# A change to a kernel

A Trainium2 kernel in raw Bass. Each change is traced through the code before it is run; then its result is given, and at the end why.

## The inputs

From the reference program:

~~~python
D_MODEL = 1024
BATCH = 1
SEQ = 256
DEPTH = 1
CHUNK = 64
D_CONV = D_MODEL
CONV_WIDTH = 31
D_SGU = D_MODEL
SGU_BLOCK = 128
SGU_GROUPS = 8
SGU_GROUP_DIM = D_SGU // SGU_GROUPS
D_IN = 2 * D_CONV + 2 * D_SGU + 2 * D_MODEL
SPLITS = (D_CONV, 2 * D_CONV, 2 * D_CONV + 2 * D_SGU, 2 * D_CONV + 2 * D_SGU + D_MODEL)
N_EXPERTS = 32
TOP_K = 4
D_EXPERT = D_MODEL
SWIGLU_LIMIT = 7.0
SWIGLU_ALPHA = 1.702
MOE_BLOCK = 128
LN_EPS = 1e-5
DEEPNORM_ALPHA = float((2 * DEPTH) ** 0.25)
DEEPNORM_BETA = float((8 * DEPTH) ** -0.25)
DEPTH_2 = 2
N_MIXERS = 2
N_POOL_LAYERS = (DEPTH_2 + 1) // 2
N_GDN_LAYERS = DEPTH_2 // 2
PLE_DIM = 256
D_FF = 4 * D_MODEL
POOL_WINDOWS = (2, 4, 8, 16)
N_POOL_GROUPS = len(POOL_WINDOWS)
POOL_GROUP = D_MODEL // N_POOL_GROUPS
GDN_HEADS = 8
GDN_HEAD_DIM = 128
GDN_KEY_DIM = GDN_HEADS * GDN_HEAD_DIM
GDN_VAL_DIM = GDN_HEADS * GDN_HEAD_DIM
GDN_CONV_DIM = 2 * GDN_KEY_DIM + GDN_VAL_DIM
CONV_WIDTH_2 = 4
RMS_EPS = 1e-6
L2_EPS = 1e-6
def setup_inputs(seed=0):
    out = dict(first_inputs(seed))
    for name, value in second_inputs(seed + 1).items():
        if name != "x":
            out[name + "_2"] = value
    return out
def setup_inputs(seed=0):
    import zlib
    import numpy as np
    out = dict(_drawn_inputs(seed))
    spreads = {}
    factors = {'b_mod': 4.473,
     'b_in': 8.0,
     'conv_b': 8.0,
     'ln_a_g': 8.0,
     'ln_a_b': 33.121,
     'b_a': 23.851,
     'ln_v_g': 8.0,
     'ln_v_b': 38.342,
     'b_s': 7.676,
     'b_b': 25.721,
     'b_out': 8.0,
     'b_router': 22.125,
     'b_gu': 8.0,
     'b_dn': 8.0,
     'post2_b': 3.048,
     'pool_b_2': 4.198,
     'gdn_norm_w_2': 25.824,
     'ple_gate_b_2': 8.0}
    for name, (base, spread) in spreads.items():
        noise = np.random.default_rng([zlib.crc32(name.encode()), seed]).standard_normal(out[name].shape)
        drawn = base * np.exp(spread * noise) if base else spread * noise
        out[name] = __import__('jax').numpy.asarray(drawn.astype(out[name].dtype))
    for name, factor in factors.items():
        out[name] = (out[name] * factor).astype(out[name].dtype)
    return out
~~~

## The kernel

This version passes the check below. Parts that the changes do not touch are left out, as marked.

~~~python
from contextlib import ExitStack
import concourse.bass as bass
from concourse import mybir
F32 = mybir.dt.float32
F32R = mybir.dt.float32r
BF16 = mybir.dt.bfloat16
I32 = mybir.dt.int32
ALU = mybir.AluOpType
ACT = mybir.ActivationFunctionType
AX = mybir.AxisListType
P = 128
BANKS = 8
BANK = 512
UK = 4
RING = 10
# ... lines 16 to 29 left out
def build(nc, A, out):
    S, D = A["x"].shape[1], A["x"].shape[2]
    NT = S // P
    ND = D // P
    NH = D // BANK
    TAPS = A["conv_w"].shape[1]
    PADC = TAPS - 1
    NE = A["w_router"].shape[2]
# ... lines 38 to 46 left out
    GTAPS = A["gdn_conv_2"].shape[1]
# ... lines 48 to 50 left out
    with ctx:
        def sb(name, shape, dt=F32):
            return ctx.enter_context(nc.sbuf_tensor(name, shape, dt))
        def sem(name):
            return ctx.enter_context(nc.semaphore(name))
        ring_base = -(-nc.sbuf_base // 32) * 32
        ring = sb("ring", [P, RING, UK, BANK])
        ring_r = nc.alloc_sbuf_tensor_at("ring_r", [P, RING, UK, BANK], F32R, offset=ring_base)
        area_base = -(-nc.sbuf_base // 32) * 32
        area = sb("area", [P, 11 * 2048])
        area_r = nc.alloc_sbuf_tensor_at("area_r", [P, 11 * 2048], F32R, offset=area_base)
# ... lines 62 to 69 left out
        before = sb("before", [P, P])
# ... lines 71 to 101 left out
        def a(i, w=1):
            return area[:, i * 2048:(i + w) * 2048]
        def feat(i):
            return a(i).rearrange("p (m t) -> p m t", t=S)
# ... lines 106 to 109 left out
        def feat_r(i):
            return area_r[:, i * 2048:(i + 1) * 2048].rearrange("p (m t) -> p m t", t=S)
        def tok_r(i):
            return area_r[:, i * 2048:(i + 1) * 2048].rearrange("p (t d) -> p t d", d=D)
        x_tok = tok(0)
        X_HIGH, X_LOW = 1, 9
# ... lines 116 to 125 left out
        C = D // BANK
        stream = []
# ... lines 128 to 164 left out
        first_unit = {}
        for n, (name, _) in enumerate(stream):
            first_unit.setdefault(name, n)
        DN_ORDER = (0, 2, 1, 3)
        NGU, NU = ND, ND + len(DN_ORDER)
        TWICE = (4, 5, 6, 7)
        ONCE_SLOTS = {0: 0, 1: 1, 2: 2, 3: 3, 8: 4, 9: 5, 10: 6, 11: 7}
        TWICE_SLOTS = ((8, 9, 10, 11), (12, 13, 14, 15))
        slot_area = [ring[:, u, :, :].rearrange("p k n -> p (k n)") for u in range(RING)] + \
                    [a(9), a(10), a(5), a(8), a(1), a(4), a(6), a(7), norm_bc[:, :]]
# ... lines 175 to 192 stand in the diff
            return RING2 + 2 * (i % SPLITS), RING2 + 2 * (i % SPLITS) + 1
        pre_slot, pre_landed, pre_loads, held = {}, {}, [0] * len(slot_area), {}
        slot_freed, pair_freed = {}, {}
        for n in range(PRE):
            slot = PRE_SLOTS[stream[n][0]][n - first_unit[stream[n][0]]]
            pre_slot[n] = slot
# ... lines 199 to 205 stand in the diff
                for x in pair_slots(i):
                    held[x] = ("used", used_at[n])
            else:
                held[slot] = ("used", used_at[n])
        def expert_slot(j, u):
            return TWICE_SLOTS[j][TWICE.index(u)] if u in TWICE else ONCE_SLOTS[u]
        def expert_landed(g, j, u):
            earlier = pre_loads[expert_slot(j, u)]
            if u in TWICE:
                return g * 16 + 16 * (earlier + 1)
            return g * (16 * EG) + 16 * (earlier + j + 1)
        def use_order(e, u):
            return e * NU + u
# ... lines 219 to 225 stand in the diff
            return pre_slot[n] if n < PRE else (n - PRE) % RING2
        def landed_count(n):
            if n < PRE:
                return pre_landed[n]
            return 16 * (pre_loads[slot_of(n)] + NE + (n - PRE) // RING2 + 1)
        def unit_high(i):
            return ring_r[:, RING2 + 2 * (i % SPLITS), :, :]
        def unit_low(i):
            return ring_r[:, RING2 + 2 * (i % SPLITS) + 1, :, :]
        assert RING2 + 2 * SPLITS == RING
        def split_unit(eng, i, part):
            raw = ring[:, i % RING2, :, :]
            if part == "high":
                eng.wait_ge(w_full[i % RING2], landed_count(PRE + i))
                eng.wait_ge(w_used, PRE + NU * NE + max(i - SPLITS + 1, 0))
                nc.scalar.activation(unit_high(i), raw, ACT.Copy).then_inc(w_high, 1)
# ... lines 242 to 247 stand in the diff
            if part == "high":
# ... lines 249 to 258 stand in the diff
            def below(self, end):
                for i in range(self.next, end):
                    split_early(self.eng, i, self.part)
                self.next = max(self.next, end)
        class Splitter:
            def __init__(self, eng, part):
                self.eng, self.part, self.next = eng, part, 0
            def below(self, end):
                for i in range(self.next, min(end, len(stream) - PRE)):
                    split_unit(self.eng, i, self.part)
                self.next = max(self.next, end)
# ... lines 270 to 329 left out
        def G(name, i=0):
            return first_group[name] + i
        def bank(g):
            return banks[g % BANKS]
        used, at = {}, [0] * BANKS
# ... lines 335 to 349 left out
        def claim(pe, g):
            if used[g] > 1:
                pe.wait_ge(bank_free[g % BANKS], used[g] - 1)
        def full(eng, g):
            eng.wait_ge(bank_full[g % BANKS], used[g])
        def emptied(eng, g):
            eng.wait_ge(bank_free[g % BANKS], used[g])
        def fills(ins, g):
            ins.then_inc(bank_full[g % BANKS], 1)
        def empties(ins, g):
            ins.then_inc(bank_free[g % BANKS], 1)
        w_full = [sem(f"w_full{u}") for u in range(len(slot_area))]
        early_high, early_split = sem("early_high"), sem("early_split")
        h_high, h_low = sem("h_high"), sem("h_low")
        w_used = sem("w_used")
# ... lines 365 to 378 left out
        late_in = sem("late_in")
# ... lines 380 to 386 left out
        wsT_ready = sem("wsT_ready")
        mod1_ready = sem("mod1_ready")
        hid_ready = sem("hid_ready")
        mod2_ready = sem("mod2_ready")
# ... lines 391 to 397 stand in the diff
        moe_pe, moe_dve, moe_act = sem("moe_pe"), sem("moe_dve"), sem("moe_act")
        over_pe, over_dve, over_act = sem("over_pe"), sem("over_dve"), sem("over_act")
        diag_ready = sem("diag_ready")
        scaled = sem("scaled")
# ... lines 402 to 430 left out
        def col(name, i):
            return cols[:, COL[name] + i:COL[name] + i + 1]
# ... lines 433 to 454 left out
        H = [dict(kb=pads[:, 0], kbg=pads[:, 1], kT=half(6, 0), kbT=half(6, 1), qT=half(7, 0), DT=half(7, 1),
# ... lines 456 to 474 left out
        spread_T = w7[:, 512:768]
        pad_end = apad[:, :, :].rearrange("p m t -> p (m t)")[:, len(WINDOWS) * 3 * P:]
        xg_o = pad_end[:, 0:512].rearrange("p (d s) -> p d s", s=BLK)
# ... lines 478 to 486 stand in the diff
        s_ = {n: sm[:, i, :, :] for i, n in enumerate(
            ("b", "al", "abs", "sp", "gl", "beta", "g", "last", "eg", "kd", "ssq", "ssk", "sso", "ea", "t0"))}
        class Steps:
# ... lines 490 to 495 left out
            def did(self, eng, where, step, pairs_ago=0):
                g, j, b = where
                if isinstance(b, int):
                    base = self.base + self.first[j] - pairs_ago * self.per
                    eng.wait_ge(self.sem, g * self.per + (base + self.main[j][step]))
                else:
                    _, blocks = b
                    eng.wait_ge(self.over_sem, blocks * self.over_len + self.over[step])
            def started(self, eng, where, less=0):
                g, j, _ = where
                eng.wait_ge(self.sem, g * self.per + (self.base + self.first[j] - less))
# ... lines 507 to 537 left out
        def _(sp):
            def load(n):
                s = slot_of(n)
                if n >= PRE + RING2:
                    sp.wait_ge(w_split, n - PRE - RING2 + 1)
                elif n >= PRE:
                    sp.wait_ge(w_used, PRE + NU * (NE - 1) + s + 1)
                else:
# ... lines 546 to 553 stand in the diff
                sp.dma_start(dst, stream[n][1]).then_inc(w_full[s], 16)
            def expert_source(u, e):
                w = A["w_gu"] if u < NGU else A["w_dn"]
                w = w[0, e:e + 1, :, :]
# ... lines 558 to 562 left out
            for v in (A["b_a"][0], A["b_b"][0], A["b_out"][0]):
                sp.dma_start(packs[r:r + ND, 1, :], rows(v)).then_inc(packs_in, 16)
                r += ND
            cw = A["conv_w"][0].rearrange("j (m n) -> (j m) n", n=P)
            for dst, src in ((packs[0:96, 2, :], A["gdn_conv_2"][0].rearrange("j (m n) -> (j m) n", n=P)),
                             (packs[0:P, 3, :], cw[0:P, :]), (packs[0:PACK_ROWS[4], 4, :], cw[P:TAPS * ND, :])):
                sp.dma_start(dst, src).then_inc(packs_in, 16)
            for n in range(PRE):
                load(n)
                if n == first_unit["a_val_0"] + 1:
                    full(sp, G("mod1T"))
                    sp.dma_start(ws_raw, A["w_s"][0].rearrange("g i j -> i g j")).then_inc(ws_in, 16)
# ... lines 575 to 580 left out
                    sp.dma_start(router_bc[:, :], A["b_router"][0:1, :].to_broadcast([P, NE])).then_inc(rows_in, 16)
            for n, (e, u) in enumerate(load_order):
                s = expert_slot(e % EG, u)
                if n >= ER:
                    sp.wait_ge(w_used, PRE + use_order(e - (EG if u in TWICE else 1), u) + 1)
                elif s < RING + 2:
                    sp.wait_ge(w_used, held[s][1])
                elif s == RING + 2:
                    sp.wait_ge(w_used, PRE)
# ... lines 590 to 593 left out
                elif s == RING + 5:
                    sp.wait_ge(moe_pe, 3)
                    sp.wait_ge(moe_act, 2)
                sp.dma_start(slot_area[s], expert_source(u, e)).then_inc(w_full[s], 16)
            sp.wait_ge(w_used, PRE + NU * (NE - 1))
            sp.dma_start(p_tok[0], A["p_2"][0, 0].rearrange("(t p) c -> p t c", p=P)).then_inc(ple_in, 16)
            sp.dma_start(ple_proj[0], A["ple_proj_2"][0].rearrange("(k p) n -> p k n", p=P)).then_inc(ple_in, 16)
            for n in range(PRE, len(stream)):
                load(n)
            for t in range(NT):
                sp.wait_ge(x_ready, 4 * NT + t + 1)
                sp.dma_start(out[0, t * P:(t + 1) * P, :], x_tok[:, t, :]).then_inc(out_done, 16)
            sp.wait_ge(out_done, 16 * NT)
        @block.gpsimd
        def _(pool):
            n = [0]
            def link(ins):
                n[0] += 1
                ins.then_inc(pool_step, 1)
                pool.wait_ge(pool_step, n[0])
# ... lines 614 to 667 left out
            def load(*pairs):
                for dst, src in pairs:
                    late[0] += 16
                    pool.dma_start(dst, src).then_inc(late_in, 16)
                pool.wait_ge(late_in, late[0])
            pool.wait_ge(w_used, used_at[first_unit["mod2_3"] + 3])
            load_norm(0)
            norm_root()
            load_norm(1)
            norm_root()
            for e in range(4):
                emptied(pool, G("convT", e))
# ... lines 680 to 687 stand in the diff
            load_norm(2)
            inverse_root(rstd[:, 1:2])
            pool.wait_ge(conv_ready, 1)
            pool.wait_ge(bgu_ready, 1)
            full(pool, G("gates_bc", 3))
            for gi, w in enumerate(WINDOWS):
                near, far = window[:, gi, 0:2, :], window[:, gi, 2, :]
                link(nc.gpsimd.memset(window[:, gi, :, :], 1.0 / w))
# ... lines 696 to 711 left out
            pool.wait_ge(w_used, PRE + NU * (NE - 1))
            pool.dma_start(pool_scale_bc, A["pool_scale_2"][0:1, :].to_broadcast([P, D])).then_inc(pool_loads, 16)
            pool.wait_ge(moe_pe, PE.base + NE // EG * PE.per - (len(PE_MAIN) - 1 - PE_MAIN.index("next_gathered")))
            for dst, src in ((pool_w, A["pool_w_2"][0].rearrange("g (k p) d -> p g k d", p=P)),
                             (pool_b_bc, A["pool_b_2"][0].rearrange("(o g) d -> o (g d)", o=1).to_broadcast([P, D]))):
                pool.dma_start(dst, src).then_inc(pool_loads, 16)
# ... lines 718 to 746 left out
        def _(pe):
            mm = nc.tensor.matmul
            owed = [False]
            def settle(ins):
                if owed[0]:
                    ins.then_inc(w_used, 1)
# ... lines 753 to 762 left out
            def unit_ready(n):
                pe.wait_ge(w_full[slot_of(n)], landed_count(n))
                return slot_area[slot_of(n)].rearrange("p (k n) -> p k n", n=BANK)
            def feature_major(name, gname, xT, n_slab, first=0, unit0=0, x_there=lambda k: None):
                n0 = first_unit[name] + unit0
                for s in range(n_slab):
                    u = [unit_ready(n0 + 2 * s), unit_ready(n0 + 2 * s + 1)]
                    for q in range(2):
                        g = G(gname, 2 * (first + s) + q)
                        claim(pe, g)
                        for m in range(2):
                            for k in range(ND):
                                c = (2 * q + m) * P
                                if q == 0 and m == 0:
                                    x_there(k)
                                ins = mm(bank(g)[:, m * S:(m + 1) * S], u[k // UK][:, k % UK, c:c + P],
                                         xT[:, k, :], start=k == 0, stop=k == ND - 1)
                                settle(ins)
                                if q == 1 and m == 1 and k == UK - 1:
                                    ins.then_inc(w_used, 1)
                        fills(ins, g)
                    owed[0] = True
            def half_slab(name, xT, s, q):
# ... lines 786 to 789 left out
                for m in range(2):
                    for k in range(ND):
# ... lines 792 to 795 left out
                        if q == 1 and m == 1 and k == UK - 1:
                            ins.then_inc(w_used, 1)
                fills(ins, g)
                owed[0] = q == 1
            def token_major(name, gname, lhs, n_slab, bias=None, first=0):
                n0 = first_unit[name]
                for s in range(n_slab):
                    u = [unit_ready(n0 + 2 * s), unit_ready(n0 + 2 * s + 1)]
                    for t in range(NT):
                        g = G(gname, NT * (first + s) + t)
                        claim(pe, g)
                        if bias is not None:
                            mm(bank(g)[:, :], ones[0:1, :], bias[0:1, BANK * (first + s):BANK * (first + s + 1)],
                               start=True, stop=False)
                        for k in range(ND):
                            ins = mm(bank(g)[:, :], lhs(k, t), u[k // UK][:, k % UK, :],
                                     start=k == 0 and bias is None, stop=k == ND - 1)
                            settle(ins)
                            if t == NT - 1 and k == UK - 1:
                                ins.then_inc(w_used, 1)
                        fills(ins, g)
                    owed[0] = True
            def late_unit(i):
                pe.wait_ge(w_split, i + 1)
# ... lines 820 to 826 stand in the diff
                mm(out_, a_[0], b_[1], start=False, stop=False)
                return mm(out_, a_[1], b_[0], start=False, stop=stop)
            def parts_of(xs, *at):
# ... lines 830 to 837 stand in the diff
                    x_half(h)
                    u = unit_parts(h)
                    for q in range(2):
                        if h == 0:
                            claim(pe, gs[q])
                        for m in range(2):
                            c = (2 * q + m) * P
                            for k in range(UK):
                                ins = three(bank(gs[q])[:, m * S:(m + 1) * S],
                                            parts_of(u, k, slice(c, c + P)),
                                            parts_of(xs, UK * h + k, slice(None)),
                                            h == 0 and m == 0 and k == 0, h == 1 and m == 1 and k == UK - 1)
                        if h == 1:
                            fills(ins, gs[q])
                    if h == 0:
                        ins.then_inc(w_used, 1)
                    else:
                        owed[0] = True
            def token_major_late(name, gname, lhs, n_slab, bias=None):
                for s in range(n_slab):
                    for h in range(2):
# ... lines 859 to 872 left out
                        if h == 0:
                            ins.then_inc(w_used, 1)
                    owed[0] = True
            xs = (feat_r(X_HIGH), feat_r(X_LOW))
            def x_parts(k, t):
                return parts_of(xs, k, slice(t * P, (t + 1) * P))
            def tokens_of(xT):
                return lambda k, t: xT[:, k, t * P:(t + 1) * P]
            def to_features(gname, src, ready, done):
                for t in range(NT):
                    pe.wait_ge(ready, done + t + 1)
# ... lines 884 to 894 left out
            def to_tokens(gname, src, wait=None):
# ... lines 896 to 911 left out
            def modulation_half(name, n0, r, kq):
# ... lines 913 to 915 left out
                for i in range(UK):
# ... lines 917 to 922 left out
                    if kt < ND - 1:
                        ins.then_inc(w_used, 1)
# ... lines 925 to 941 left out
            feature_major_early("a_gate_1", "a_gate", h_parts, 2, lambda h: pe.wait_ge(h_low, 2 + 2 * h))
# ... lines 943 to 963 left out
            for q in range(4):
# ... lines 965 to 972 left out
                fills(ins, g)
            feature_major("g_b_1", "g_b", hT, 1, first=1)
            for q in range(4):
                emptied(pe, G("mix", q))
            half_slab("w_b", feat(5), 0, 0)
            pe.wait_ge(conv_ready, 1)
            to_tokens("convT", feat(3))
            half_slab("w_b", feat(5), 0, 1)
# ... lines 981 to 989 stand in the diff
                claim(pe, g)
                for i in range(4):
                    ins = mm(bank(g)[:, i * P:(i + 1) * P], ones[:, :], gate_diag[:, 4 * q + i, :],
# ... lines 993 to 1000 stand in the diff
                pe.wait_ge(xn_ready, 2 * NT + t + 1)
                for hf in range(NH):
                    g = G("h2T", NH * t + hf)
                    claim(pe, g)
# ... lines 1005 to 1008 left out
                    fills(ins, g)
# ... lines 1010 to 1058 left out
            def gate_and_up(w, x, last):
                for kt in range(ND):
# ... lines 1061 to 1068 left out
                    elif last:
                        ins.then_inc(w_used, 1)
# ... lines 1071 to 1074 left out
            def activation_T(w, i, bk):
                DV.did(pe, w, f"act{i}")
                for j in range(2):
                    pairs = e_act[:, 2 * i * P:2 * (i + 1) * P].rearrange("p (f k) -> p k f", k=2)
# ... lines 1079 to 1087 left out
            def down(w, last):
                for n, v in enumerate(DN_ORDER):
# ... lines 1090 to 1098 left out
                    if last:
                        ins.then_inc(w_used, 1)
# ... lines 1101 to 1139 left out
            def last_block(w):
# ... lines 1141 to 1147 left out
                scatter(spread_T, y_blk).then_inc(w_used, 1)
# ... lines 1149 to 1158 left out
            pe.wait_ge(moe_act, AC.base + NE // EG * AC.per)
# ... lines 1160 to 1204 left out
            def tile_features(gname, t, done):
                pe.wait_ge(x_ready, done + t + 1)
# ... lines 1207 to 1209 left out
            def high_by_high(name, g, highs, h, t):
# ... lines 1211 to 1214 left out
                pe.wait_ge(x_high, highs + NH * t + hf + 1)
# ... lines 1216 to 1219 left out
            def with_lows(name, g, gname, h, t):
# ... lines 1221 to 1231 left out
                elif t == NT - 1:
                    ins.then_inc(w_used, 1)
            def ffn(i):
                gname = f"xT_{i}"
# ... lines 1236 to 1297 left out
            def z_half(s, h):
# ... lines 1299 to 1308 left out
                if h == 0:
                    ins.then_inc(w_used, 1)
# ... lines 1311 to 1314 left out
            pe.wait_ge(late_in, 128)
# ... lines 1316 to 1449 left out
            def out_part(n_unit, t):
# ... lines 1451 to 1461 left out
                if t == NT - 1 and h == 0:
                    ins.then_inc(w_used, 1)
# ... lines 1464 to 1478 left out
        def _(act):
            f = nc.scalar.activation
            n = [0]
            def link(ins):
                n[0] += 1
                ins.then_inc(act_step, 1)
                act.wait_ge(act_step, n[0])
            def load(dst, src, s):
                act.dma_start(dst, src).then_inc(s, 16)
# ... lines 1488 to 1497 left out
            early = EarlySplitter(act, "high")
# ... lines 1499 to 1501 left out
            def pairs(gname, fn, qs=range(4)):
                for q in qs:
                    g = G(gname, q)
                    full(act, g)
                    for m in range(2):
                        ins = fn(2 * q + m, bank(g)[:, m * S:(m + 1) * S])
                    empties(ins, g)
            act.wait_ge(mod1_ready, 1)
            for q in (0, 2):
                g = G("hT", q)
                full(act, g)
                for m in (2 * q, 2 * q + 1):
                    ins = f(feat(8)[:, m, :], bank(g)[:, m % 2 * S:(m % 2 + 1) * S], ACT.Identity,
                            bias=modc[:, m:m + 1], scale=sc1p[:, m:m + 1])
                empties(ins, g)
            for q in range(4):
                emptied(act, G("hT", q))
                f(feat_r(1)[:, 2 * q:2 * q + 2, :], feat(8)[:, 2 * q:2 * q + 2, :], ACT.Copy).then_inc(h_high, 1)
# ... lines 1520 to 1526 left out
            def sigmoid_b(m, ps):
# ... lines 1528 to 1545 left out
            early.below(8)
            gelu_v(1)
            modulation_row(1)
            early.below(11)
            pairs("u", gelu_u, (0, 1))
            early.below(13)
            pairs("u", gelu_u, (2, 3))
            early.below(15)
# ... lines 1554 to 1573 stand in the diff
            act.wait_ge(mod2_ready, 1)
            act.wait_ge(bgu_ready, 1)
            def scaled_features(t, hf):
                g = G("h2T", NH * t + hf)
                full(act, g)
                for m in range(4):
                    mi = 4 * hf + m
                    ins = f(feat(1)[:, mi, t * P:(t + 1) * P], bank(g)[:, m * P:(m + 1) * P], ACT.Identity,
                            bias=modc[:, 24 + mi:25 + mi], scale=sc2p[:, mi:mi + 1])
# ... lines 1583 to 1598 left out
            def act_block(w, st, y):
# ... lines 1600 to 1605 left out
                if isinstance(w[2], int):
                    act.wait_ge(w_used, w[0] * (EG * NU) + (PRE + (w[1] + 1) * NU))
# ... lines 1608 to 1610 left out
            f(bgu_parts, bgu_split, ACT.Copy).then_inc(moe_act, 1)
            act.wait_ge(moe_pe, 2)
            f(xg[1], banks[FIRST[1]][:, :].rearrange("p (d s) -> p d s", s=2 * BLK), ACT.Copy).then_inc(moe_act, 1)
# ... lines 1614 to 1640 left out
            def copy_high(gname, t):
                for hf in range(NH):
                    g = G(gname, NH * t + hf)
                    full(act, g)
                    f(feat_r(X_HIGH)[:, 4 * hf:4 * hf + 4, t * P:(t + 1) * P],
                      bank(g)[:, :].rearrange("p (m c) -> p m c", c=P), ACT.Copy).then_inc(x_high, 1)
# ... lines 1647 to 1685 left out
            def silu(s):
                act.wait_ge(conv4_ready, s + 1)
                f(sl[s % 2], sl[s % 2], ACT.Silu).then_inc(silu_ready, 1)
# ... lines 1689 to 1696 left out
            for s in range(6):
# ... lines 1698 to 1700 left out
                for q in range(2):
# ... lines 1702 to 1705 left out
                    for m in range(2):
                        ins = f(sl[s % 2][:, 2 * q + m, :], bank(g)[:, m * S:(m + 1) * S], ACT.Copy,
                                scale=col("gdn_conv", (GTAPS - 1) * 3 * ND + 4 * s + 2 * q + m))
# ... lines 1709 to 1717 left out
            f(s_["sp"], s_["abs"], ACT.Ln, bias=1.0).then_inc(gdn_act, 1)
# ... lines 1719 to 1758 left out
            def o_high(n_):
                for q in range(2):
                    g = G(f"oT.{n_}", q)
                    full(act, g)
                    f(tok_r(4)[:, n_, q * BANK:(q + 1) * BANK], bank(g)[:, :], ACT.Copy).then_inc(x_high, 1)
# ... lines 1764 to 1807 left out
        def _(dve):
            v = nc.vector
            n = [0]
            def link(ins):
                n[0] += 1
                ins.then_inc(dve_step, 1)
                dve.wait_ge(dve_step, n[0])
# ... lines 1815 to 1835 left out
            def normalise(dst, src, ready):
                moments()
                root_there()
                for t in range(NT):
                    v.tensor_scalar(dst[:, t, :], src[:, t, :], mv[:, t, 0:1], rstd[:, t:t + 1],
                                    ALU.subtract, ALU.mult).then_inc(ready, 1)
            norm = [0]
            def layer_norm(x, ready=None, after=lambda t: None):
# ... lines 1844 to 1846 left out
                for t in range(NT):
                    n[0] += 1
                    v.scalar_tensor_tensor(x[:, t, :], x[:, t, :], mv[:, t, 0:1], gain_bc[:, :],
                                           ALU.subtract, ALU.mult).then_inc(dve_step, 1)
# ... lines 1851 to 1895 left out
            early = EarlySplitter(dve, "low")
# ... lines 1897 to 1905 left out
            for q in range(4):
                dve.wait_ge(h_high, q + 1)
                v.tensor_tensor(feat_r(2)[:, 2 * q:2 * q + 2, :], feat(8)[:, 2 * q:2 * q + 2, :],
                                feat_r(1)[:, 2 * q:2 * q + 2, :], ALU.subtract).then_inc(h_low, 1)
# ... lines 1910 to 1926 left out
            def taps(c, j):
                for i in range(4):
                    m, done = 4 * c + i, 4 * (TAPS * c + j) + i
# ... lines 1930 to 1932 left out
                    else:
                        dve.wait_ge(conv_step, done - 3)
# ... lines 1935 to 1982 left out
            def weigh(nm, i, q):
                emptied(dve, G("g_b" if nm == "w_b" else "g_a", q))
                g = G(nm, q)
                full(dve, g)
                for m in range(2):
                    mi = 2 * q + m
                    ins = v.scalar_tensor_tensor(feat(i)[:, mi, :], bank(g)[:, m * S:(m + 1) * S],
                                                 col("b_b" if nm == "w_b" else "b_a", mi), feat(i)[:, mi, :],
                                                 ALU.add, ALU.mult)
# ... lines 1992 to 2003 stand in the diff
                v.tensor_scalar(gate_diag[:, m, :], ident[:, :], modc[:, c:c + 1], None, ALU.mult)\
# ... lines 2005 to 2031 stand in the diff
            link(v.memset(place[:, :, :], -1.0))
            link(v.memset(gate_of[:, :, :], 0.0))
            dve.wait_ge(b_out_in, 16)
            for q in range(2):
                emptied(dve, G("gates_bc", q))
# ... lines 2037 to 2043 left out
            highs = [0]
            def low_part(g, dst, high):
                highs[0] += 1
                dve.wait_ge(x_high, highs[0])
# ... lines 2048 to 2050 left out
            def x_low(gname, t):
                for hf in range(NH):
                    ms, ts = slice(4 * hf, 4 * hf + 4), slice(t * P, (t + 1) * P)
                    low_part(G(gname, NH * t + hf), feat_r(X_LOW)[:, ms, ts], feat_r(X_HIGH)[:, ms, ts])
            def residual_half(gname, t, hf, alpha):
                g = G(gname, NT * hf + t)
                full(dve, g)
                xs = x_tok[:, t, hf * BANK:(hf + 1) * BANK]
                empties(v.scalar_tensor_tensor(xs, xs, alpha, bank(g)[:, :], ALU.mult, ALU.add), g)
                emptied(dve, g)
                piece_stats(x_tok, t, hf)
# ... lines 2062 to 2068 stand in the diff
                full(dve, g)
                empties(v.tensor_tensor(y, bank(g)[:, :], g1_bc[:, cs], ALU.mult), g)
                emptied(dve, g)
                link(v.tensor_tensor(x_tok[:, t, cs], x_tok[:, t, cs], y, ALU.add))
                piece_stats(x_tok, t, hf)
            def tile_norms(t):
# ... lines 2075 to 2081 left out
                v.tensor_scalar(tok(3)[:, t, :], x_tok[:, t, :], mv[:, t, 0:1], rstd[:, t:t + 1],
                                ALU.subtract, ALU.mult).then_inc(xn_ready, 1)
# ... lines 2084 to 2163 left out
            def gated(w):
# ... lines 2165 to 2167 left out
                for i in range(2):
                    cs = slice(i * 256, (i + 1) * 256)
# ... lines 2170 to 2221 left out
            for t in range(NT):
                for hf in range(NH):
                    g = G("moe", 2 * t + hf)
                    full(dve, g)
                    cs = slice(hf * BANK, (hf + 1) * BANK)
                    empties(v.tensor_tensor(ytmp[:, t, cs], bank(g)[:, :], g2_bc[:, cs], ALU.mult), g)
                for hf in range(NH):
                    cs = slice(hf * BANK, (hf + 1) * BANK)
# ... lines 2230 to 2244 left out
            def ffn(i):
# ... lines 2246 to 2268 left out
                for s in range(NH):
                    for t in range(NT):
                        emptied(dve, G(f"gate_{i}", NT * s + t))
                        emptied(dve, G(f"proj_{i}", NT * s + t))
                        cs = slice(s * BANK, (s + 1) * BANK)
# ... lines 2274 to 2304 left out
            def qkv_tokens(s):
                for t in range(NT):
                    g = G(f"qkvT{s}", t)
                    full(dve, g)
                    dst = tok(2 + s // 2)[:, t, (s % 2) * BANK:(s % 2 + 1) * BANK]
                    empties(v.tensor_copy(dst, bank(g)[:, :]), g)
            for s in range(6):
# ... lines 2312 to 2316 left out
                for j in range(GTAPS - 1):
                    for m in range(4):
                        w = col("gdn_conv", j * 3 * ND + 4 * s + m)
                        src, dst = cp[:, s % 2, m, j:j + S], sl[s % 2][:, m, :]
                        n[0] += 1
                        v.scalar_tensor_tensor(dst, src, w, dst, ALU.mult, ALU.add).then_inc(dve_step, 1)
# ... lines 2323 to 2363 left out
            link(v.scalar_tensor_tensor(s_["sp"], s_["al"], 0.0, s_["sp"], ALU.max, ALU.add))
# ... lines 2365 to 2396 left out
            def decay_logs(n_, q):
                g = G(f"g_row.{n_}", q)
                for i in range(4):
                    h = 4 * q + i
                    ps, mask, dst = bank(g)[:, i * P:(i + 1) * P], decay_mask[:, :], H[n_]["DT"][:, h]
                    if len(dst.shape) == 3:
                        ps, mask = (t.rearrange("p (c d) -> p c d", c=2) for t in (ps, mask))
# ... lines 2404 to 2416 left out
            def decayed(nm, n_):
                DT = H[n_]["DT"]
# ... lines 2419 to 2499 left out
            def o_low(n_):
                for q in range(2):
                    cs = slice(q * BANK, (q + 1) * BANK)
# ... lines 2503 to 2620 left out
def kernel(**inputs):
# ... lines 2622 to 2626 left out
    for name, value in inputs.items():
        array = np.ascontiguousarray(value)
        arrays[f"in_{name}"] = array
        A[name] = nc.dram_tensor(f"in_{name}", array.shape, mybir.dt.from_np(array.dtype), kind="ExternalInput").ap()
# ... lines 2631 to 2634 left out
~~~

## The check

Each version is built for the chip and then run in the instruction-level simulator with its race detector on. The run must end, and the outputs must be finite and agree with the reference within bounds. A version can fail by a data race, a semaphore race, a deadlock, NaN or inf, wrong values, a read of memory that it has not written, or a refusal by the build. The simulator fills memory that was never written with NaN and refuses most reads of bytes that still belong to an earlier tile.

## Change 1, to the kernel above

~~~diff
--- before.py
+++ after.py
@@ -175,18 +175,22 @@
         ER = NU + len(TWICE)
         PRE_SLOTS = dict(mod1=tuple(range(8)), a_gate_0=(8, 9), a_gate_1=(0, 1), a_val_0=(2, 3), a_val_1=(0, 1),
                          v_0=(2, 3), v_1=(0, 1), u_0=(2, 3), u_1=(0, 1), g_a_0=(2, 3), g_a_1=(0, 1),
-                         g_b_0=(2, 3), g_b_1=(0, 1), w_b=(2, 3, 0, 1), w_a=(4, 5, 6, 7), w_out=(8, 9, 10, 11),
+                         g_b_0=(2, 3), g_b_1=(0, 1), w_b=(2, 3, 0, 1), w_a=(4, 5, 6, 7), w_out=(2, 3, 0, 1),
                          mod2_0=(12, 16, 17, 18), mod2_1=(12, 16, 17, 18), mod2_2=(12, 16, 17, 18),
                          mod2_3=(12, 16, 17, 18))
-        PRE_PARTS = ("a_gate_1", "a_val_0", "a_val_1", "u_0", "u_1", "g_a_0", "g_a_1", "g_b_0")
+        PRE_PARTS = ("a_gate_1", "a_val_0", "a_val_1", "u_0", "u_1", "g_a_0", "g_a_1", "g_b_0", "w_a", "w_out")
+        HIGH_SLOTS = dict(w_a=(8, 9, 10, 11), w_out=(14, 12, 8, 9))
         PE_ORDER = ("mod1", "a_gate_0", "a_gate_1", "a_val_0", "mod2_0", "a_val_1", "mod2_1", "v_0", "mod2_2", "v_1",
                     "mod2_3", "u_0", "u_1", "g_a_0", "g_a_1", "g_b_0", "g_b_1", "w_b", "w_a", "w_out")
         used_at, split_at = {}, {}
         for name in PE_ORDER:
             for i in range(len(PRE_SLOTS[name])):
                 used_at[first_unit[name] + i] = len(used_at) + 1
+        high_slot = {}
         for name in PRE_PARTS:
-            for i in range(2):
+            for i in range(len(PRE_SLOTS[name])):
+                if name in HIGH_SLOTS:
+                    high_slot[len(split_at)] = HIGH_SLOTS[name][i]
                 split_at[first_unit[name] + i] = len(split_at)
         split_unit_of = {i: n for n, i in split_at.items()}
         def pair_slots(i):
@@ -199,7 +203,11 @@
             slot_freed[n] = held.get(slot)
             pre_loads[slot] += 1
             pre_landed[n] = 16 * pre_loads[slot]
-            if n in split_at:
+            if n in split_at and split_at[n] in high_slot:
+                i = split_at[n]
+                pair_freed[i] = [held[high_slot[i]]] if high_slot[i] in held else []
+                held[slot] = held[high_slot[i]] = ("used", used_at[n])
+            elif n in split_at:
                 i = split_at[n]
                 held[slot] = ("split", i + 1)
                 pair_freed[i] = [held[x] for x in pair_slots(i) if x in held]
@@ -219,7 +227,7 @@
         def ahead_of_use(x):
             e, u = x
             return use_order(e, u) - (NU if u in TWICE else 0)
-        load_order = sorted(((0, u) for u in range(NU)), key=lambda x: expert_slot(*x)) + \
+        load_order = sorted(((0, u) for u in range(NU)), key=lambda x: (held[expert_slot(*x)][1], expert_slot(*x))) + \
             sorted(((e, u) for e in range(1, NE) for u in range(NU)), key=ahead_of_use)
         LATE = {name: n - PRE for name, n in first_unit.items() if n >= PRE}
         def slot_of(n):
@@ -242,6 +250,16 @@
             else:
                 eng.wait_ge(w_high, i + 1)
                 nc.vector.tensor_tensor(unit_low(i), raw, unit_high(i), ALU.subtract).then_inc(w_split, 1)
+        area_of_slot = (9, 10, 5, 8, 1, 4)
+        def part_high(i):
+            if i not in high_slot:
+                return unit_high(i)
+            if high_slot[i] < RING:
+                return ring_r[:, high_slot[i], :, :]
+            a0 = area_of_slot[high_slot[i] - RING] * 2048
+            return area_r[:, a0:a0 + 2048].rearrange("p (k n) -> p k n", n=BANK)
+        def part_low(i):
+            return unit_low(i) if i not in high_slot else ring_r[:, slot_of(split_unit_of[i]), :, :]
         def split_early(eng, i, part):
             n = split_unit_of[i]
             raw = ring[:, slot_of(n), :, :]
@@ -249,10 +267,17 @@
                 eng.wait_ge(w_full[slot_of(n)], landed_count(n))
                 for kind, count in pair_freed[i]:
                     eng.wait_ge(w_used if kind == "used" else early_split, count)
-                nc.scalar.activation(unit_high(i), raw, ACT.Copy).then_inc(early_high, 1)
+                if high_slot.get(i, 0) in (RING, RING + 1):
+                    eng.wait_ge(areas_free, 1)
+                elif high_slot.get(i, 0) == RING + 4:
+                    eng.wait_ge(w_used, used_at[first_unit["g_b_0"] + 1])
+                elif high_slot.get(i, 0) == RING + 2:
+                    eng.wait_ge(w_used, used_at[first_unit["w_b"] + 3])
+                nc.scalar.activation(part_high(i), raw, ACT.Copy).then_inc(early_high, 1)
             else:
                 eng.wait_ge(early_high, i + 1)
-                nc.vector.tensor_tensor(unit_low(i), raw, unit_high(i), ALU.subtract).then_inc(early_split, 1)
+                raw = ring_r[:, slot_of(n), :, :].bitcast(F32)
+                nc.vector.tensor_tensor(part_low(i), raw, part_high(i), ALU.subtract).then_inc(early_split, 1)
         class EarlySplitter:
             def __init__(self, eng, part):
                 self.eng, self.part, self.next = eng, part, 0
@@ -391,7 +416,9 @@
         xn_ready = sem("xn_ready")
         conv_ready = sem("conv_ready")
         v_ready = sem("v_ready")
-        m_ready = sem("m_ready")
+        m_ready, m_high, m_low = sem("m_ready"), sem("m_high"), sem("m_low")
+        ya_high, ya_low = sem("ya_high"), sem("ya_low")
+        bias_high, bias_rest = sem("bias_high"), sem("bias_rest")
         route_ready = sem("route_ready")
         bgu_ready = sem("bgu_ready")
         areas_free = sem("areas_free")
@@ -478,9 +505,8 @@
         slots_o = pad_end[:, 512:640].rearrange("p (t s) -> p t s", s=BLK)
         bgu_parts = w7[0:96, 1024:2048].bitcast(BF16)
         bgu_raw = a(3)[0:96, :]
-        bgu_res = a(1)[0:96, :]
         bgu_split = a(4)[0:96, 1024:2048].bitcast(BF16)
-        bgu_tmp = a(4)[0:96, 0:512].bitcast(BF16)
+        bgu_tmp = a(4)[0:96, 0:1024].bitcast(BF16)
         b_dn_sb = area[0:NE, 4 * 2048:4 * 2048 + D]
         R = {n: rt[:, i, :, :] for i, n in enumerate(
             ("logits", "above", "equal", "prefix", "tmp", "sel", "ex", "gates", "pos", "tmp2"))}
@@ -546,8 +572,6 @@
                     if slot_freed[n]:
                         kind, count = slot_freed[n]
                         sp.wait_ge(w_used if kind == "used" else early_split, count)
-                    if stream[n][0] == "w_out" and s >= RING:
-                        sp.wait_ge(areas_free, 1)
                 dst = slot_area[s]
                 if len(stream[n][1].shape) == 3:
                     dst = dst.rearrange("p (k n) -> p k n", n=BANK)
@@ -680,8 +704,7 @@
                 emptied(pool, G("mix", e))
             load(*[(bgu_raw[NE * r:NE * (r + 1), :], A["b_gu"][0]) for r in range(3)],
                  (b_dn_sb, A["b_dn"][0]))
-            for q in range(4):
-                emptied(pool, G("yaT", q))
+            full(pool, G("gates_bc", 0))
             pool.dma_start(b_out_bc, A["b_out"][0:1, :].to_broadcast([P, D])).then_inc(b_out_in, 16)
             for t in (0, 0, 1):
                 inverse_root(rstd[:, t:t + 1])
@@ -820,7 +843,7 @@
                 return unit_high(i), unit_low(i)
             def early_unit(i):
                 pe.wait_ge(early_split, i + 1)
-                return unit_high(i), unit_low(i)
+                return part_high(i), part_low(i)
             def three(out_, a_, b_, start, stop):
                 ins = mm(out_, a_[0], b_[0], start=start, stop=False)
                 settle(ins)
@@ -830,8 +853,8 @@
                 return tuple(x[(slice(None),) + at] for x in xs)
             def feature_major_late(name, gname, xs, slab, gi):
                 feature_major_parts(lambda h: late_unit(LATE[name] + 2 * slab + h), gname, xs, gi)
-            def feature_major_early(name, gname, xs, gi, x_half=lambda h: None):
-                feature_major_parts(lambda h: early_unit(split_at[first_unit[name] + h]), gname, xs, gi, x_half)
+            def feature_major_early(name, gname, xs, gi, x_half=lambda h: None, unit0=0):
+                feature_major_parts(lambda h: early_unit(split_at[first_unit[name] + unit0 + h]), gname, xs, gi, x_half)
             def feature_major_parts(unit_parts, gname, xs, gi, x_half=lambda h: None):
                 gs = [G(gname, gi), G(gname, gi + 1)]
                 for h in range(2):
@@ -981,9 +1004,9 @@
             half_slab("w_b", feat(5), 1, 0)
             to_features("yaT", tok(8), xn_ready, NT)
             half_slab("w_b", feat(5), 1, 1)
-            for q in range(4):
-                emptied(pe, G("yaT", q))
-            feature_major("w_a", "w_a", feat(2), C)
+            ya_parts = (feat_r(8), feat_r(2))
+            feature_major_early("w_a", "w_a", ya_parts, 0, lambda h: pe.wait_ge(ya_low, 2 + 2 * h))
+            feature_major_early("w_a", "w_a", ya_parts, 2, unit0=2)
             pe.wait_ge(diag_ready, 1)
             for q in range(4):
                 g = G("gates_bc", q)
@@ -993,8 +1016,27 @@
                              start=True, stop=True)
                     settle(ins)
                 fills(ins, g)
-            pe.wait_ge(m_ready, 4)
-            token_major("w_out", "w_out", tokens_of(feat(6)), C)
+            def w_out_part(c, h, t):
+                g = G("w_out", NT * c + t)
+                u = early_unit(split_at[first_unit["w_out"] + 2 * c + h])
+                if h == 0:
+                    claim(pe, g)
+                for k in range(UK):
+                    ins = three(bank(g)[:, :], parts_of((feat_r(7), feat_r(6)), UK * h + k, slice(t * P, (t + 1) * P)),
+                                parts_of(u, k, slice(None)), h == 0 and k == 0, h == 1 and k == UK - 1)
+                if h == 1:
+                    fills(ins, g)
+                if t == NT - 1 and h == 0:
+                    ins.then_inc(w_used, 1)
+                elif t == NT - 1:
+                    owed[0] = True
+            for h in range(2):
+                pe.wait_ge(m_low, 2 + 2 * h)
+                for t in range(NT):
+                    w_out_part(0, h, t)
+            for t in range(NT):
+                for h in range(2):
+                    w_out_part(1, h, t)
             h2T = feat(1)
             pe.wait_ge(rows_in, 48)
             for t in range(NT):
@@ -1554,20 +1596,41 @@
             pairs("g_a", sigmoid_a, (0, 1))
             early.below(16)
             pairs("g_a", sigmoid_a, (2, 3))
-            pairs("g_b", sigmoid_b)
+            pairs("g_b", sigmoid_b, (0, 1))
+            early.below(18)
+            pairs("g_b", sigmoid_b, (2, 3))
+            early.below(20)
             for hf in range(NH):
                 for t in range(NT):
                     g = G("convT", NT * hf + t)
                     full(act, g)
                     empties(f(tok(8)[:, t, hf * BANK:(hf + 1) * BANK], bank(g)[:, :], ACT.Copy), g)
-            pairs("yaT", lambda m, ps: f(feat(2)[:, m, :], ps, ACT.Silu, bias=col("ln_a_b", m),
-                                         scale=col("ln_a_g", m)))
+            for q in range(4):
+                pairs("yaT", lambda m, ps: f(feat(2)[:, m, :], ps, ACT.Silu, bias=col("ln_a_b", m),
+                                             scale=col("ln_a_g", m)), (q,))
+                emptied(act, G("yaT", q))
+                full(act, G("yaT", 3))
+                f(feat_r(8)[:, 2 * q:2 * q + 2, :], feat(2)[:, 2 * q:2 * q + 2, :], ACT.Copy).then_inc(ya_high, 1)
+            early.below(22)
+            act.wait_ge(late_in, 64)
+            f(bgu_split, bgu_raw, ACT.Copy).then_inc(bias_high, 1)
+            act.wait_ge(bias_rest, 1)
+            f(bgu_split[NE:2 * NE, :], bgu_raw[NE:2 * NE, :], ACT.Copy)
+            f(bgu_tmp[2 * NE:3 * NE, :], bgu_raw[2 * NE:3 * NE, :], ACT.Copy).then_inc(bias_high, 1)
+            def m_parts(qs):
+                for q in qs:
+                    act.wait_ge(m_ready, q + 1)
+                    f(feat_r(7)[:, 2 * q:2 * q + 2, :], feat(6)[:, 2 * q:2 * q + 2, :], ACT.Copy).then_inc(m_high, 1)
+            early.below(23)
+            m_parts((0, 1))
+            early.below(24)
+            act.wait_ge(bias_rest, 2)
+            f(bgu_split[2 * NE:3 * NE, :], bgu_raw[2 * NE:3 * NE, :], ACT.Copy).then_inc(bias_high, 1)
+            m_parts((2, 3))
             for q in range(4):
                 g = G("gates_bc", q)
                 full(act, g)
                 if q < 2:
-                    for i in range(4):
-                        emptied(act, G("yaT", i))
                     empties(f(g1_bc[:, q * BANK:(q + 1) * BANK], bank(g)[:, :], ACT.Copy), g)
                 else:
                     empties(f(g2_bc[:, (q - 2) * BANK:(q - 1) * BANK], bank(g)[:, :], ACT.Copy), g)
@@ -1992,12 +2055,14 @@
                     if m == 0:
                         link(ins)
                 empties(ins, g)
+            early.below(18)
             weigh("w_b", 7, 0)
             for q in range(4):
                 emptied(dve, G("convT", q))
             all_stats(tok(8))
             normalise(tok(8), tok(8), xn_ready)
             weigh("w_b", 7, 1)
+            early.below(20)
             for m in range(2 * ND):
                 c = 16 + m if m < ND else 32 + m
                 n[0] += 1
@@ -2005,27 +2070,37 @@
                     .then_inc(dve_step, 1)
             dve.wait_ge(dve_step, n[0])
             tick(diag_ready)
-            def bias_thirds(r, hf):
-                ps, cs = slice(NE * r, NE * (r + 1)), slice(hf * 1024, (hf + 1) * 1024)
-                src = bgu_raw[ps, cs]
-                for i in range(r):
-                    link(v.tensor_copy(bgu_tmp[ps, 0:1024], src))
-                    link(v.tensor_tensor(bgu_res[ps, cs], src, bgu_tmp[ps, 0:1024], ALU.subtract))
-                    src = bgu_res[ps, cs]
-                link(v.tensor_copy(bgu_split[ps, cs], src))
-            for q in range(2):
-                weigh("w_b", 7, 2 + q)
-            dve.wait_ge(late_in, 64)
-            for k in range(4):
-                bias_thirds(k // 2, k % 2)
+            def low_of(dst, src, high, highs, done, q):
+                dve.wait_ge(highs, q + 1)
+                v.tensor_tensor(dst[:, 2 * q:2 * q + 2, :], src[:, 2 * q:2 * q + 2, :], high[:, 2 * q:2 * q + 2, :],
+                                ALU.subtract).then_inc(done, 1)
+            weigh("w_b", 7, 2)
             for q in range(4):
+                low_of(feat_r(2), feat(2), feat_r(8), ya_high, ya_low, q)
+            weigh("w_b", 7, 3)
+            early.below(22)
+            dve.wait_ge(bias_high, 1)
+            v.tensor_tensor(bgu_raw, bgu_raw, bgu_split, ALU.subtract).then_inc(bias_rest, 1)
+            def mixture(q):
                 weigh("w_a", 6, q)
-                if q < 2:
-                    bias_thirds(2, q)
                 emptied(dve, G("w_a", q))
                 emptied(dve, G("w_b", q))
                 v.tensor_tensor(feat(6)[:, 2 * q:2 * q + 2, :], feat(6)[:, 2 * q:2 * q + 2, :],
                                 feat(7)[:, 2 * q:2 * q + 2, :], ALU.add).then_inc(m_ready, 1)
+            for q in range(2):
+                mixture(q)
+            dve.wait_ge(bias_high, 2)
+            ps = slice(2 * NE, 3 * NE)
+            v.tensor_tensor(bgu_raw[ps, :], bgu_raw[ps, :], bgu_tmp[ps, :], ALU.subtract).then_inc(bias_rest, 1)
+            early.below(23)
+            for q in range(2):
+                low_of(feat_r(6), feat(6), feat_r(7), m_high, m_low, q)
+            early.below(24)
+            for q in range(2, 4):
+                mixture(q)
+            for q in range(2, 4):
+                low_of(feat_r(6), feat(6), feat_r(7), m_high, m_low, q)
+            dve.wait_ge(bias_high, 3)
             dve.wait_ge(consts, 2)
             link(v.reciprocal(inv_pos[:, :], inv_pos[:, :]))
             tick(bgu_ready)
@@ -2062,7 +2137,7 @@
             def residual(gname, t, alpha):
                 for hf in range(NH):
                     residual_half(gname, t, hf, alpha)
-            gated_y = a(7)
+            gated_y = a(2)
             def gated_residual(t, hf):
                 cs, i = slice(hf * BANK, (hf + 1) * BANK), NT * hf + t
                 g, y = G("w_out", i), gated_y[:, i * BANK:(i + 1) * BANK]
~~~

### Trace

1. The hunks, in order.
- Slot tables: w_out raw moves to ring 2,3,0,1. w_a and w_out become split units with `HIGH_SLOTS`.
- `held`/`pair_freed`: one high slot per unit, low written over the raw slot.
- `load_order`: sorted by `held`.
- `split_early`: `part_high`, `part_low`, added w_used and areas_free waits, raw read through `ring_r...bitcast(F32)`.
- Semaphores: m_high, m_low, ya_high, ya_low, bias_high, bias_rest.
- `bgu_res` is dropped and `bgu_tmp` doubled.
- SP: w_out loses its areas_free wait.
- Pool: b_out_bc waits on gates_bc 0 instead of yaT emptied.
- PE: w_a as three products, and `w_out_part`.
- ACT and DVE: below(18..24), ya/m parts, bias thirds shared.
- `gated_y`: a(7) to a(2).

2. Numbering. The two-unit names take split indices 0 to 15, w_a takes 16..19, w_out 20..23. high_slot is 16:8, 17:9, 18:10, 19:11, 20:14, 21:12, 22:8, 23:9. `slot_area` gives 10=a(9), 11=a(10), 12=a(5), 14=a(1), and `area_of_slot=(9,10,5,8,1,4)` agrees. RING2 and SPLITS are defined in left-out lines; raw slots 0..3 and the assert fit 4 and 3, so pairs are (4,5),(6,7),(8,9).

3. Are w_a slots free? Unit 15 has 15%3=0 and holds 4,5; unit 13 holds 6,7; unit 14 holds 8,9. Raw w_a 0 waits used(15). High slots 8 and 9 both wait used(14), since `pair_slots` marked both. Slots 10 and 11 have no `held` entry, but ACT waits `areas_free` 1, the wait SP had for them. Units 22 and 23 wait used(w_a+0) and used(w_a+1), the last readers of 8 and 9. Closed by `slot_freed`, `pair_freed` and the areas_free wait.

4. Unit 20 writes a(1), the high part of h. Its last printed PE reader is g_b_0; g_b_1 takes `hT`. The wait is `used_at[first_unit["g_b_0"] + 1]`. The other occupant, `bgu_res`, is deleted. feat(1) is rewritten as h2T only after h2T transposes, which PE issues after all w_out; the Trainium skill's TensorE page states that MATMULs complete in program order. Unit 21 writes a(5), the w_b input, and waits used(w_b+3), plus mod2_3 through `held[12]`. Closed.

5. In-place low: DVE reads raw and writes the same bytes elementwise. ACT's read of raw is ordered by early_high i+1. The bitcast names the same bytes that the DMA filled. PE sees f32r operands written as f32r. At fp32 with two inputs there is no half-split port mode. Closed.

6. Can ACT below(18) block its own supply? SP is in order: w_b+2 and w_b+3 (slots 0,1) wait for g_b_1's two units, the last one settled at the next matmul with `settle`, the half slab (0,0) of w_b. That needs mix emptied and a bank for w_b 0. ACT has already emptied g_b 0,1 before below(18). If w_b is eight groups after g_b, group 0 needs only g_b 0. The group table and lines 786-795 are left out, so this is consistent with the printed code but not fully shown. below(20) needs units 18,19 in 6,7 and areas_free; the tick of areas_free is left out. A tick after convT is emptied would deadlock, and no printed line shows one.

7. below(22) on ACT waits used(w_b+3), which is settled by w_a's first product. That product needs ya_low 2 and early_split 17. ACT has issued all four ya_high before below(22); DVE does `low_of` for ya after w_b 2 and before below(22). No cycle. Unit 22 needs w_a 0 used, incremented at the end of h=0. Unit 23 needs w_a 1 used, settled by w_a+2's first product, whose split 18 is done.

8. Middle handshakes. ACT: bias_high 1, bias_rest 1, bias_high 2, below(23), m_parts 0,1, below(24), bias_rest 2, bias_high 3, m_parts 2,3. DVE: below(22), bias_high 1, bias_rest 1, mixture 0,1, bias_high 2, bias_rest 2, below(23), low 0,1, below(24), mixture 2,3, low 2,3, bias_high 3. Each wait's increment stands earlier in the other list. Closed.

9. Bias values. Rows 0:32 keep bf16(raw). DVE subtracts it on 96 rows. Rows 32:64 become bf16(rest). Rows 64:96 take tmp, subtract it, then round again: the third part. `bgu_tmp` is written only on rows 64:96, while b_dn_sb is rows 0:32 of a(4), so no overlap. `bgu_tmp` at 1024 words ends where `bgu_split` begins. The rows 32:64 copy has no increment, but the next ACTIVATE on the FIFO carries bias_high 2. Both DVE inputs start in the same quadrant each time (0 and 0, then 64 and 64). late_in 64 follows Pool's mix and convT waits. Closed.

10. ya high overwrites tok(8). `full(act, G("yaT", 3))` puts every transpose read before the first write; `emptied(act, G("yaT", q))` orders ACT's own feat(2) write before its read. Does waiting for group 3 at q=0 starve PE? yaT is four groups, and nothing in groups 0..3 waits for their own emptying unless they share a bank. Then DVE writes feat_r(2) after ya_high q+1; PE waits 2, then 4. Closed.

11. m high overwrites feat(7) after m_ready q+1, which follows DVE's read of it. m low is in place in feat(6), after m_high. PE waits m_low 2, 4. Could w_out 0 residual damage a(7) while w_out 2 reads it? `gated_y = a(2)` avoids that; a(2)'s ya low was last read by w_a, before w_out was full. Other users of a(2) at that time are in left-out lines.

12. w_out counting: (0,0,t=1) increments unit 0; (0,1,1) owes; (1,0,0) settles unit 1; (1,0,1) increments unit 2; (1,1,1) owes unit 3, as `token_major` did. start is only at h=0,k=0, stop at h=1,k=3. Groups t=0 and t=1 are separate groups, hence separate banks. Each is claimed once. The counts reach PRE.

13. Are b_out_bc and g1_bc safe if they lie in a(8)? Their location is left out. Both now follow gates_bc full, after all w_a matmuls, the last of which follow ya_low 4. ACT's removed emptied waits are covered by its own per-q waits. Pool blocking there starves nobody printed: gates_bc needs diag_ready and w_a, neither from Pool's later work.

14. `load_order` reads held for expert 0's slots 0..11; all are "used" entries after the change, so SP's `held[s][1]` against w_used is right in kind, and the order now follows use. Expert 1's slot 12 waits PRE, after unit 21's high is read.

15. Weighing: no fault follows from the printed lines. The riskiest new access is the ya high write over tok(8), closed by `full(act, G("yaT", 3))`. The remaining risk is a deadlock through the unseen areas_free tick, SP's left-out waits or the group table, then an unseen user of a(2) or a(1). The forecast is that the version passes.

Verdict before the run: it passes the check (chance of passing: 74 in 100).

### Result

The version read memory that it had not written, or went out of bounds.

~~~text
RuntimeError: Attempt to read data for sbuf tensor ring_r_49 (id: 7) accessed memory that's potentially conflicting with
  - ring (line 53, 
~~~

## Why change 1 failed

Another version passed the same check. Against the failing version (the hunks that bear on the fault; 2 others are left out):

~~~diff
--- before.py
+++ after.py
@@ -250,33 +250,29 @@
             else:
                 eng.wait_ge(w_high, i + 1)
                 nc.vector.tensor_tensor(unit_low(i), raw, unit_high(i), ALU.subtract).then_inc(w_split, 1)
-        area_of_slot = (9, 10, 5, 8, 1, 4)
+        area_of_slot = {RING: 9, RING + 1: 10, RING + 2: 5, RING + 4: 1}
+        def slot_parts(x):
+            if x < RING:
+                return ring_r[:, x, :, :]
+            return tok_r(area_of_slot[x]).rearrange("p t (k n) -> p (t k) n", n=BANK)
         def part_high(i):
-            if i not in high_slot:
-                return unit_high(i)
-            if high_slot[i] < RING:
-                return ring_r[:, high_slot[i], :, :]
-            a0 = area_of_slot[high_slot[i] - RING] * 2048
-            return area_r[:, a0:a0 + 2048].rearrange("p (k n) -> p k n", n=BANK)
+            return slot_parts(high_slot[i]) if i in high_slot else unit_high(i)
         def part_low(i):
-            return unit_low(i) if i not in high_slot else ring_r[:, slot_of(split_unit_of[i]), :, :]
+            return slot_parts(slot_of(split_unit_of[i])) if i in high_slot else unit_low(i)
         def split_early(eng, i, part):
             n = split_unit_of[i]
-            raw = ring[:, slot_of(n), :, :]
+            raw = slot_area[slot_of(n)].rearrange("p (k n) -> p k n", n=BANK)
             if part == "high":
                 eng.wait_ge(w_full[slot_of(n)], landed_count(n))
                 for kind, count in pair_freed[i]:
                     eng.wait_ge(w_used if kind == "used" else early_split, count)
-                if high_slot.get(i, 0) in (RING, RING + 1):
+                if high_slot.get(i, 0) == RING + 1:
                     eng.wait_ge(areas_free, 1)
-                elif high_slot.get(i, 0) == RING + 4:
-                    eng.wait_ge(w_used, used_at[first_unit["g_b_0"] + 1])
                 elif high_slot.get(i, 0) == RING + 2:
                     eng.wait_ge(w_used, used_at[first_unit["w_b"] + 3])
                 nc.scalar.activation(part_high(i), raw, ACT.Copy).then_inc(early_high, 1)
             else:
                 eng.wait_ge(early_high, i + 1)
-                raw = ring_r[:, slot_of(n), :, :].bitcast(F32)
                 nc.vector.tensor_tensor(part_low(i), raw, part_high(i), ALU.subtract).then_inc(early_split, 1)
         class EarlySplitter:
             def __init__(self, eng, part):
~~~

The message names a read through `ring_r` of bytes that conflict with `ring`. Likely the first such read is the first DVE early split. Unit 0 is the first of `a_gate_1`, with raw slot 0. SP fills that slot through `slot_area`, which is built from `ring[:, u, :, :]`. ACT reads it as `ring` and writes its high part elsewhere through `unit_high`. Change 1 then makes DVE execute `raw = ring_r[:, slot_of(n), :, :].bitcast(F32)`. No write under `ring_r` has followed the DMA there, so the simulator still assigns the bytes to `ring` and refuses the read. `bitcast` changes the dtype, not the tensor. The rule is the check's own (bytes that still belong to another tile), confirmed by the message.

The passing version deletes that line and takes `raw` from `slot_area`, so the DVE input carries the DMA's name. The low part of a unit with a high slot still overwrites its raw slot, through `ring_r` for slots below `RING`, so the in-place write was not the fault. The slot moves are not needed for this message.

Only the checker objects to this read. `ring_r` is allocated at `ring_base`, so the address is the same. DVE's `early_high` wait follows ACT's `w_full` wait, and the DMA page says data has landed at the full count. The repair therefore satisfies the name check and moves no byte of this read. The chip was not run.

The trace in hindsight. Step 5 went wrong. It closed with "The bitcast names the same bytes that the DMA filled" and tested only address, order and port mode. It assumed that the same bytes suffice, although the check goes by the tensor that owns them. The printed code shows the mismatch: `dst = slot_area[s]` is `ring` for slots below `RING`, while the new `raw` is `ring_r`. The removed reading, `raw = ring[:, slot_of(n), :, :]`, was still in force for both engines before change 1. That kept the writer's and the reader's names equal in the passing kernel, where `ring_r` was read only where ACT, DVE or Pool had written it.

The same step said "PE sees f32r operands written as f32r", which holds for the parts but does not cover DVE's raw input. Step 15 then ranked the high write over `tok(8)` as riskiest and left out the one moved read. The unit and slot counts in steps 2 and 3 agree with the printed tables.

To carry over. When a change moves a read to an aliasing tensor allocated at the same offset, check that the last writer of those bytes used that tensor; a `bitcast` of the alias does not give it the other tensor's ownership.
